# A change to a kernel

A Trainium2 kernel in Tile for eight cores. Each change is traced through the code before it is run; then its result is given, and at the end why.

## The inputs

From the reference program:

~~~python
D_MODEL = 2048
BATCH = 1
SEQ = 512
DEPTH = 1
CHUNK = 64
Q_BLOCK = 128
HEAD_DIM = 64
N_HEADS_DIFF = D_MODEL // (4 * HEAD_DIM)
N_HEADS_SB = D_MODEL // (4 * HEAD_DIM)
N_HEADS_CH = D_MODEL // (4 * HEAD_DIM)
DIFF_WIDTH = N_HEADS_DIFF * 2 * HEAD_DIM
SB_WIDTH = N_HEADS_SB * HEAD_DIM
CH_WIDTH = N_HEADS_CH * HEAD_DIM
MIX_WIDTH = DIFF_WIDTH + SB_WIDTH + CH_WIDTH
QKV_WIDTH = 3 * MIX_WIDTH
LEFT_CHUNKS = 8
BAND = (LEFT_CHUNKS + 1) * CHUNK
MAX_REL = 128
N_REL = (CHUNK - 1) + MAX_REL + 1
D_FF = 5632
CONV_WIDTH = 3
NORM_EPS = 1e-6
SUBLN_EPS = 1e-5
kernel_name = 'hybrid_chunk_causal_diff_sb_band_encoder'
_drawn_inputs = setup_float32
def setup_float32(seed: int = 0) -> dict:
    key = jax.random.key(0)
    ks = jax.random.split(key, 20)
    def nrm(k, shape, scale):
        return jax.random.normal(k, shape, jnp.float32) * scale
    def gain(k, shape):
        return 1.0 + nrm(k, shape, 0.05)
    return {
        'x': nrm(ks[0], (BATCH, SEQ, D_MODEL), 1.0),
        'attn_norm': gain(ks[1], (DEPTH, D_MODEL)),
        'w_qkv': nrm(ks[2], (DEPTH, D_MODEL, QKV_WIDTH), D_MODEL ** -0.5),
        'lambda_q1': nrm(ks[3], (DEPTH, HEAD_DIM), 0.1),
        'lambda_k1': nrm(ks[4], (DEPTH, HEAD_DIM), 0.1),
        'lambda_q2': nrm(ks[5], (DEPTH, HEAD_DIM), 0.1),
        'lambda_k2': nrm(ks[6], (DEPTH, HEAD_DIM), 0.1),
        'diff_subln': gain(ks[7], (DEPTH, 2 * HEAD_DIM)),
        'sb_norm': gain(ks[8], (DEPTH, N_HEADS_SB, HEAD_DIM)),
        'rel_bias': nrm(ks[9], (DEPTH, N_HEADS_CH, N_REL), 0.2),
        'ch_norm': gain(ks[10], (DEPTH, N_HEADS_CH, HEAD_DIM)),
        'w_o': nrm(ks[11], (DEPTH, MIX_WIDTH, D_MODEL), MIX_WIDTH ** -0.5),
        'ffn_norm': gain(ks[12], (DEPTH, D_MODEL)),
        'w_gate': nrm(ks[13], (DEPTH, D_MODEL, D_FF), D_MODEL ** -0.5),
        'w_up': nrm(ks[14], (DEPTH, D_MODEL, D_FF), D_MODEL ** -0.5),
        'conv_w': nrm(ks[15], (DEPTH, CONV_WIDTH, D_FF), CONV_WIDTH ** -0.5),
        'conv_b': nrm(ks[16], (DEPTH, D_FF), 0.02),
        'w_down': nrm(ks[17], (DEPTH, D_FF, D_MODEL), D_FF ** -0.5),
        'final_norm': gain(ks[18], (D_MODEL,)),
    }
def setup_float32(seed=0):
    import zlib
    import numpy as np
    out = dict(_drawn_inputs(seed))
    spreads = {}
    factors = {'lambda_q1': 4.379,
     'lambda_k1': 3.175,
     'lambda_q2': 64.0,
     'sb_norm': 2.939,
     'ch_norm': 2.73,
     'conv_b': 6.856,
     'diff_subln': 4.242,
     'ffn_norm': 3.115}
    for name, (base, spread) in spreads.items():
        noise = np.random.default_rng([zlib.crc32(name.encode()), seed]).standard_normal(out[name].shape)
        drawn = base * np.exp(spread * noise) if base else spread * noise
        out[name] = jnp.asarray(drawn.astype(out[name].dtype))
    for name, factor in factors.items():
        out[name] = (out[name] * factor).astype(out[name].dtype)
    return out
def setup_inputs():
    return {k: jnp.asarray(v).astype(jnp.bfloat16) for k, v in setup_float32(0).items()}
~~~

## The kernel

This version passes the check below.

~~~python
import numpy as np
import concourse.bass as bass
from concourse import mybir
BF = mybir.dt.bfloat16
F32 = mybir.dt.float32
ACT = mybir.ActivationFunctionType
ALU = mybir.AluOpType
AX = mybir.AxisListType
GROUPS = [list(range(8))]
CORES = ("core_a", "core_b", "hbm")
NEG = -30000.0
def input_shard_spec():
    return {
        "w_o": (None, None, CORES),
        "w_gate": (None, None, CORES),
        "w_up": (None, None, CORES),
        "w_down": (None, None, CORES),
        "conv_w": (None, None, CORES),
        "conv_b": (None, CORES),
        "sb_norm": (None, CORES, None),
        "ch_norm": (None, CORES, None),
        "rel_bias": (None, CORES, None),
        "ffn_norm": (None, CORES),
        "final_norm": (CORES,),
    }
def _alibi_table():
    p = np.arange(128)[:, None]
    j = np.arange(512)[None, :]
    dist = np.abs(p - j + 384).astype(np.float32)
    tab = np.stack([-(2.0 ** (-(h + 1))) * dist for h in range(8)]).astype(np.float32)
    mask = (j - 384) // 64 > p // 64
    tab = np.where(mask[None], np.float32(NEG), tab)
    return tab.reshape(8 * 128, 512)
def kernel(tc, ins, outs):
    nc = tc.nc
    PE, DVE, SC, PL, SP = nc.tensor, nc.vector, nc.scalar, nc.gpsimd, nc.sync
    pid = SP.partition_id()
    pid_g = PL.partition_id()
    out = outs[0][0]
    x = ins["x"][0]
    alibi_dram = nc.inline_tensor(_alibi_table(), name="alibi_table")
    relrow_dram = nc.dram_tensor("relrow_scratch", [1, 640], BF)
    SC.preload_act_table_set("natural_log_exp_and_others")
    P = tc.sbuf_pool(name="persist", bufs=1)
    pp = P.__enter__()
    psA_cm = tc.psum_pool(name="ps", bufs=1)
    ps = psA_cm.__enter__()
    def bankA(shape, dt=F32, name="pa"):
        return ps.tile(shape, dt, tag="A", bufs=3, name=name)
    def bankG(shape, dt=F32, name="pg"):
        return ps.tile(shape, dt, tag="G", bufs=4, name=name)
    wo = pp.tile([128, 16, 256], BF, name="wo")
    wgu = pp.tile([128, 16, 1408], BF, name="wgu")
    wd = pp.tile([128, 8, 5, 256], BF, name="wd")
    wd6 = pp.tile([64, 8, 256], BF, name="wd6")
    ygd = [pp.tile([128, 8, 256], BF, name=f"ygd{h}") for h in range(2)]
    ygs = [pp.tile([128, 8, 256], BF, name=f"ygs{h}") for h in range(2)]
    xg = [[pp.tile([128, 8, 256 + 4 * m], BF, name=f"xg{h}_{m}") for m in range(2)] for h in range(2)]
    x1T = pp.tile([128, 2, 512], BF, name="x1T")
    xsend = [[pp.tile([128, 256 + 4 * m], BF, name=f"xsend{h}_{m}") for m in range(2)] for h in range(2)]
    ph1_cm = tc.sbuf_pool(name="ph1", bufs=1)
    p1 = ph1_cm.__enter__()
    w1 = p1.tile([128, 16, 2, 3, 64], BF, name="w1")
    w2 = p1.tile([128, 16, 3, 128], BF, name="w2")
    wd_flat = wd[:].rearrange("p r t d -> p (r t d)")
    x0 = p1.tile([128, 2, 2048], BF, name="x0")
    xs = [x0[:], wd_flat[:, 0:4096].rearrange("p (b d) -> p b d", b=2)]
    hT = [p1.tile([128, 16, 256], BF, name=f"hT{h}") for h in range(2)]
    xcol = p1.tile([128, 4, 256], BF, name="xcol")
    ones_f = pp.tile([128, 128], F32, name="ones_f")
    DVE.memset(ones_f[:], 1.0)
    ident_f = pp.tile([128, 128], F32, name="ident_f")
    PL.affine_select(out=ident_f[:], in_=ones_f[:], pattern=[[-1, 128]], compare_op=ALU.is_equal, fill=0.0, base=0, channel_multiplier=1)
    ident = pp.tile([128, 128], BF, name="ident")
    DVE.tensor_copy(ident[:], ident_f[:])
    anti = pp.tile([128, 128], BF, name="anti")
    PL.affine_select(out=anti[:], in_=ones_f[:], pattern=[[1, 128]], compare_op=ALU.is_equal, fill=0.0, base=-127, channel_multiplier=1)
    anti96 = pp.tile([96, 96], BF, name="anti96")
    PL.affine_select(out=anti96[:], in_=ones_f[0:96, 0:96], pattern=[[1, 96]], compare_op=ALU.is_equal, fill=0.0, base=-95, channel_multiplier=1)
    nones = pp.tile([128, 128], BF, name="nones")
    DVE.memset(nones[:], -1.0)
    negU = pp.tile([128, 128], BF, name="negU")
    PL.affine_select(out=negU[:], in_=nones[:], pattern=[[-1, 128]], compare_op=ALU.is_ge, fill=0.0, base=0, channel_multiplier=1)
    ones_b = pp.tile([128, 128], BF, name="ones_b")
    DVE.memset(ones_b[:], 1.0)
    ones_d = pp.tile([128, 128], BF, name="ones_d")
    DVE.memset(ones_d[:], 1.0 / 128)
    ones_s = pp.tile([128, 128], BF, name="ones_s")
    DVE.memset(ones_s[:], 0.0)
    DVE.memset(ones_s[0:64, 0:64], 1.0 / 64)
    DVE.memset(ones_s[64:128, 64:128], 1.0 / 64)
    onec = pp.tile([128, 1], BF, name="onec")
    DVE.memset(onec[:], 1.0)
    nhalf = pp.tile([128, 2], F32, name="nhalf")
    DVE.memset(nhalf[:], -0.5)
    eps6 = pp.tile([128, 1], F32, name="eps6")
    DVE.memset(eps6[:], 1e-6)
    eps5 = pp.tile([128, 1], F32, name="eps5")
    DVE.memset(eps5[:], 1e-5)
    def load_x(h, c):
        SP.dma_start(
            out=xs[h][:, :, c * 512:(c + 1) * 512],
            in_=x[h * 256:(h + 1) * 256, c * 512:(c + 1) * 512].rearrange("(b p) d -> p b d", p=128),
        )
    wq = ins["w_qkv"][0]
    wq1 = wq[:, 3072:6144].rearrange("(k p) (s c) -> p k s c", p=128, c=512)
    wq2 = wq[:, 0:3072].rearrange("(k p) (s c) -> p k s c", p=128, c=1024)
    def load_w1(c):
        for k in range(4 * c, 4 * c + 4):
            SP.dma_start(out=w1[:, k].rearrange("p t s c -> p (t s) c"), in_=wq1[:, k, :, bass.ds(pid * 64, 64)])
    def load_w2(c):
        for k in range(4 * c, 4 * c + 4):
            SP.dma_start(out=w2[:, k], in_=wq2[:, k, :, bass.ds(pid * 128, 128)])
    grow = pp.tile([16, 128], BF, name="grow")
    SC.dma_start(out=grow[:], in_=ins["attn_norm"][0].rearrange("(k p) -> k p", p=128))
    relb = pp.tile([2, 96], BF, name="relb")
    SC.dma_start(out=relb[:], in_=ins["rel_bias"][0, 0].rearrange("(a p) -> a p", p=96))
    for c in range(4):
        load_x(0, c)
    for c in range(4):
        load_w1(c)
    for c in range(4):
        load_x(1, c)
    for c in range(4):
        load_w2(c)
    alibi = pp.tile([128, 512], BF, name="alibi")
    PL.dma_start(out=alibi[:], in_=alibi_dram[bass.ds(pid_g * 128, 128), :])
    prow = pp.tile([31, 128], BF, name="prow")
    DVE.memset(prow[:], 0.0)
    PL.dma_start(out=prow[2:3, :], in_=ins["diff_subln"][0:1, :])
    PL.dma_start(out=prow[3:4, 0:64], in_=ins["sb_norm"][0, 0:1, :])
    PL.dma_start(out=prow[3:4, 64:128], in_=ins["ch_norm"][0, 0:1, :])
    lamv = pp.tile([128, 4, 64], BF, name="lamv")
    for i, n in enumerate(("lambda_q1", "lambda_k1", "lambda_q2", "lambda_k2")):
        PL.dma_start(out=lamv[:, i, :], in_=ins[n][0:1, :].broadcast_to([128, 64]))
    PL.dma_start(out=prow[4:6, :], in_=ins["ffn_norm"][0].rearrange("(a p) -> a p", p=128))
    for j in range(4):
        cv = ins["conv_w"][0, j, :] if j < 3 else ins["conv_b"][0, :]
        PL.dma_start(out=prow[6 + 5 * j:11 + 5 * j, :], in_=cv[0:640].rearrange("(t p) -> t p", p=128))
    PL.dma_start(out=prow[26:29, 0:64], in_=ins["conv_w"][0, :, 640:704])
    PL.dma_start(out=prow[29:30, 0:64], in_=ins["conv_b"][0:1, 640:704])
    gfin = pp.tile([128, 256], BF, name="gfin")
    PL.dma_start(out=gfin[:], in_=ins["final_norm"].rearrange("(o d) -> o d", o=1).broadcast_to([128, 256]))
    gcol_p = bankG([128, 16], BF, name="gcol_p")
    PE.transpose(gcol_p[:], grow[:], ident[0:16, 0:16])
    gcol_f = pp.tile([128, 16], F32, name="gcol_f")
    DVE.tensor_copy(gcol_f[:], gcol_p[:])
    def cw(j, t, m):
        c = 6 + 5 * j + t if t < 5 else 26 + j
        return prm[0:m, c:c + 1]
    prm = pp.tile([128, 32], F32, name="prm")
    neglam = pp.tile([128, 1], F32, name="neglam")
    gy_f = pp.tile([128, 2], F32, name="gy_f")
    gffn_f = prm[:, 4:6]
    def parameters(after, after2):
        prm_p = bankG([128, 32], BF, name="prm_p")
        tp_ = PE.transpose(prm_p[:, 0:31], prow[:], ident[0:31, 0:31])
        tc.add_manual_dep(tp_.ins, after.ins.name, mybir.DependencyInfo(mybir.DependencyClass.NoSync, mybir.DependencyReason.DATA), reason="order")
        DVE.tensor_copy(prm[:, 0:31], prm_p[:, 0:31])
        lam2 = pp.tile([128, 2, 64], F32, name="lam2")
        l2 = DVE.tensor_tensor(lam2[:], lamv[:, 0:4:2, :], lamv[:, 1:4:2, :], ALU.mult)
        tc.add_manual_dep(l2.ins, after2.ins.name, mybir.DependencyInfo(mybir.DependencyClass.NoSync, mybir.DependencyReason.DATA), reason="order")
        lams = pp.tile([128, 2], F32, name="lams")
        DVE.tensor_reduce(lams[:], lam2[:], AX.X, ALU.add)
        lame = pp.tile([128, 2], F32, name="lame")
        SC.activation(lame[:], lams[:], ACT.Exp)
        DVE.tensor_tensor(neglam[:], lame[:, 1:2], lame[:, 0:1], ALU.subtract)
        DVE.tensor_scalar(neglam[:], neglam[:], -0.2, None, ALU.add)
        DVE.tensor_scalar(gy_f[:, 0:1], prm[:, 2:3], 0.8, None, ALU.mult)
        DVE.tensor_copy(gy_f[:, 1:2], prm[:, 3:4])
    qbc = p1.tile([128, 2, 512], BF, name="qbc")
    qa = p1.tile([128, 2, 512], BF, name="qa")
    for q in (qbc, qa):
        DVE.memset(q[64:128, 0, :], 0.0)
        DVE.memset(q[0:64, 1, :], 0.0)
    kbc = p1.tile([128, 512], BF, name="kbc")
    ka = p1.tile([128, 512], BF, name="ka")
    vbc = p1.tile([128, 4, 2, 64], BF, name="vbc")
    va = p1.tile([128, 4, 128], BF, name="va")
    rb2 = [p1.tile([128, 256], F32, name=f"rb{h}") for h in range(2)]
    rst = [p1.tile([128, 2], F32, name=f"rst{h}") for h in range(2)]
    def broadcast_rows(pool, r, dst):
        rh = pool.tile([128, 2], BF, name="rh", tag="rh", bufs=1)
        DVE.tensor_copy(rh[:], r[:])
        parts = pool.tile([128, 2, 2], F32, name="rpt", tag="rpt", bufs=1)
        DVE.tensor_copy(parts[:, 0, :], rh[:])
        DVE.tensor_tensor(parts[:, 1, :], r[:], rh[:], ALU.subtract)
        dg = pool.tile([128, 2, 2, 128], BF, name="dgr", tag="dgr", bufs=1)
        for l in range(2):
            for b in range(2):
                DVE.tensor_scalar(dg[:, l, b, :], ident[:], parts[:, l, b:b + 1], None, ALU.mult)
        rp = bankG([128, 256], name="rp")
        for l in range(2):
            PE.matmul(rp[:], ones_b[:], dg[:, l].rearrange("p b c -> p (b c)"), start=l == 0, stop=l == 1)
        DVE.tensor_copy(dst[:], rp[:])
    def rms_x(h):
        ssq = p1.tile([128, 2], F32, name=f"ssq{h}")
        for b in range(2):
            SC.activation(wd_flat[:, 4096 + b * 2048:6144 + b * 2048], xs[h][:, b, :], ACT.Square, accum_out=ssq[:, b:b + 1])
        lg = p1.tile([128, 2], F32, name=f"lg{h}")
        SC.activation(lg[:], ssq[:], ACT.Ln, scale=1.0 / 2048, bias=eps6[:])
        SC.activation(rst[h][:], lg[:], ACT.Exp, scale=-0.5)
        broadcast_rows(p1, rst[h], rb2[h])
    def transpose_chunk(h, c):
        tp = ps.tile([128, 4, 256], BF, tag="T", bufs=1, name="tp")
        for j in range(4):
            for b in range(2):
                PE.transpose(tp[:, j, b * 128:(b + 1) * 128], xs[h][:, b, (4 * c + j) * 128:(4 * c + j + 1) * 128], ident[:])
        DVE.tensor_tensor(hT[h][:, 4 * c:4 * c + 4, :], tp[:], gcol_f[:, 4 * c:4 * c + 4].unsqueeze(2).broadcast_to([128, 4, 256]), ALU.mult)
    def qk_chunk(h, g, c, qk):
        for k in range(4 * c, 4 * c + 4):
            if g == 1:
                lq, lk = (w1[:, k, t, 0:2].rearrange("p s c -> p (s c)") for t in range(2))
            else:
                lq, lk = w2[:, k, 0, :], w2[:, k, 1, :]
            st, sp = k == 0, k == 15
            PE.matmul(qk[:, 0, :], lq, hT[h][:, k, :], start=st, stop=sp, skip_group_check=True)
            last = PE.matmul(qk[:, 1, :], lk, hT[h][:, k, :], start=False, stop=sp, skip_group_check=True)
        return last
    def v_chunk(h, g, c, vv):
        for k in range(4 * c, 4 * c + 4):
            rv = w1[:, k, :, 2, :] if g == 1 else w2[:, k, 2, :]
            for b in range(2):
                PE.matmul(vv[:, 2 * h + b, :], hT[h][:, k, b * 128:(b + 1) * 128], rv, start=k == 0 and b == 0 and h == 0, stop=k == 15, skip_group_check=True)
    def qkv_evac(h, g, qk, vv):
        q, kk, v = (qbc, kbc, vbc) if g == 1 else (qa, ka, va)
        cs = slice(h * 256, h * 256 + 256)
        lo, hi = slice(0, 64), slice(64, 128)
        DVE.scalar_tensor_tensor(q[lo, 0, cs], qk[lo, 0, :], 0.125, rb2[h][lo], ALU.mult, ALU.mult)
        if g == 1:
            DVE.tensor_tensor(kk[lo, cs], qk[hi, 0, :], rb2[h][hi], ALU.mult)
            DVE.scalar_tensor_tensor(q[hi, 1, cs], qk[lo, 1, :], 0.125, rb2[h][lo], ALU.mult, ALU.mult)
            d = DVE.tensor_tensor(kk[hi, cs], qk[hi, 1, :], rb2[h][hi], ALU.mult)
        else:
            DVE.scalar_tensor_tensor(q[hi, 1, cs], qk[hi, 0, :], 0.125, rb2[h][hi], ALU.mult, ALU.mult)
            d = DVE.tensor_tensor(kk[:, cs], qk[:, 1, :], rb2[h][:], ALU.mult)
        for b in range(2):
            o = v[:, 2 * h + b]
            if g == 1:
                o = o.rearrange("p s c -> p (s c)")
            SC.activation(o, vv[:, 2 * h + b, :], ACT.Copy, scale=rst[h][:, b:b + 1])
        return d
    def qkv_tiles():
        return bankA([128, 2, 256], name="qk")
    def v_tile():
        return bankA([128, 4, 128], name="vv")
    def band_table():
        relc = pp.tile([96, 2], BF, name="relc")
        relc_p = bankG([96, 2], BF, name="relc_p")
        PE.transpose(relc_p[:], relb[:], ident[0:2, 0:2])
        DVE.tensor_copy(relc[:], relc_p[:])
        relp = bankG([1, 192], name="relp")
        PE.matmul(relp[:, 0:96], relc[:, 1:2], anti96[:], start=True, stop=True)
        PE.matmul(relp[:, 96:192], relc[:, 0:1], anti96[:], start=False, stop=True, skip_group_check=True)
        relrow = pp.tile([1, 640], BF, name="relrow")
        DVE.memset(relrow[:], 1.0)
        DVE.tensor_copy(relrow[:, 383:575], relp[:])
        DVE.tensor_scalar(relrow[:, 0:383], relrow[:, 0:383], relrow[:, 383:384], None, ALU.mult)
        DVE.tensor_scalar(relrow[:, 575:640], relrow[:, 575:640], relrow[:, 574:575], None, ALU.mult)
        SC.dma_start(out=relrow_dram[:, :], in_=relrow[:])
        band = pp.tile([128, 512], BF, name="band")
        src = relrow_dram[0:1, 0:512]
        SC.dma_start(out=band[:], in_=bass.AP(src.tensor, src.offset, [[1, 128], [1, 512]]))
        PL.memset(band[64:128, 448:512], NEG)
        return band
    def stick_breaking(h, oT):
        blocks = [(0, 256), (1, 128)] if h == 0 else [(0, 256), (1, 256), (2, 256), (3, 128)]
        tiles = [blocks[i:i + 2] for i in range(0, len(blocks), 2)]
        where = {}
        zs, sps = [], []
        for ti, bl in enumerate(tiles):
            W = sum(w for _, w in bl)
            z = bankG([128, W], name="z")
            off = 0
            for i, (kb, w) in enumerate(bl):
                PE.matmul(z[:, off:off + w], kbc[:, kb * 128:(kb + 1) * 128], qbc[:, 0, h * 256 + 256 - w:h * 256 + 256], start=i == 0, stop=True, skip_group_check=True)
                where[kb] = (ti, off, w)
                off += w
            zs.append(z)
        for ti, bl in enumerate(tiles):
            W = sum(w for _, w in bl)
            e = p1.tile([128, 512], F32, name="sbe", tag="sbe", bufs=2)
            DVE.tensor_scalar(e[:, :W], zs[ti][:], 40.0, None, ALU.min)
            SC.activation(e[:, :W], e[:, :W], ACT.Exp)
            SC.activation(e[:, :W], e[:, :W], ACT.Ln, bias=1.0)
            sp = p1.tile([128, 512], BF, name="sbsp", tag="sbsp", bufs=2)
            DVE.tensor_tensor(sp[:, :W], zs[ti][:], e[:, :W], ALU.max)
            sps.append(sp)
        def diag_off(kb):
            return where[kb][1] + (128 if kb == 2 * h + 1 and where[kb][2] == 256 else 0)
        def mask(t, kb):
            d = t[:, diag_off(kb):diag_off(kb) + 128]
            PL.affine_select(out=d, in_=d, pattern=[[1, 128]], compare_op=ALU.is_gt, fill=0.0, base=0, channel_multiplier=-1)
        for kb in (2 * h, 2 * h + 1):
            mask(sps[where[kb][0]], kb)
        for kb, w in blocks:
            ti, off, _ = where[kb]
            PE.matmul(zs[ti][:, off:off + w], negU[:], sps[ti][:, off:off + w], start=False, stop=True, skip_group_check=True)
            for kb2, w2_ in blocks[kb + 1:]:
                t2, o2, _ = where[kb2]
                PE.matmul(zs[ti][:, off + w - w2_:off + w], nones[:], sps[t2][:, o2:o2 + w2_], start=False, stop=True, skip_group_check=True)
        aas = []
        for ti, bl in enumerate(tiles):
            W = sum(w for _, w in bl)
            a = p1.tile([128, 512], BF, name="sba", tag="sba", bufs=2)
            SC.activation(a[:, :W], zs[ti][:], ACT.Exp)
            aas.append(a)
        for kb in (2 * h, 2 * h + 1):
            mask(aas[where[kb][0]], kb)
        for n, (kb, w) in enumerate(blocks):
            ti, off, _ = where[kb]
            PE.matmul(oT[0:64, 256 - w:256], vbc[:, kb, 0, :], aas[ti][:, off:off + w], start=n == 0, stop=n == len(blocks) - 1, skip_group_check=True)
    def softmax_block(i, maps, table, flipm, kk, name, bank=bankG):
        W = (i + 1) * 128
        nm = len(maps)
        negm = p1.tile([128, 2], F32, name=name + "m", tag=name + "m", bufs=2)
        ls = p1.tile([128, 2], F32, name=name + "l", tag=name + "l", bufs=2)
        e = p1.tile([128, nm, 512], BF, name=name + "e", tag=name + "e", bufs=2)
        joint = nm * W <= 512
        banks = bank if isinstance(bank, (list, tuple)) else [bank] * nm
        if joint:
            s = banks[0]([128, nm, W], name="s")
            tiles = [(s, m) for m in range(nm)]
        else:
            tiles = [(banks[m]([128, 1, W], name="s"), 0) for m in range(nm)]
        pt = tiles[0][0][:].rearrange("p m w -> p (m w)")[:, 0:W]
        dg = p1.tile([128, 2, 128], BF, name=name + "d", tag=name + "d", bufs=2)
        pts = p1.tile([128, 512], BF, name=name + "p", tag=name + "p", bufs=2)
        def scores():
            for m, q in enumerate(maps):
                s, j = tiles[m]
                PE.matmul(s[:, j, :], q[:, i * 128:(i + 1) * 128], kk[:, 0:W], start=j == 0, stop=False, skip_group_check=True)
                PE.matmul(s[:, j, :], flipm[:], table[:, 384 - i * 128:512], start=False, stop=True, skip_group_check=True)
                if not joint:
                    DVE.tensor_reduce(negm[:, m:m + 1], s[:, 0, :], AX.X, ALU.max, negate=True)
            if joint:
                DVE.tensor_reduce(negm[:, 0:nm], tiles[0][0][:], AX.X, ALU.max, negate=True)
            for m in range(nm):
                s, j = tiles[m]
                SC.activation(e[:, m, :W], s[:, j, :], ACT.Exp, bias=negm[:, m:m + 1], accum_out=ls[:, m:m + 1])
            rl = p1.tile([128, 2], F32, name=name + "r", tag=name + "r", bufs=2)
            DVE.reciprocal(rl[:, 0:nm], ls[:, 0:nm])
            if nm == 2:
                DVE.tensor_tensor(rl[:, 1:2], rl[:, 1:2], neglam[:], ALU.mult)
            for m in range(nm):
                DVE.tensor_scalar(dg[:, m, :], ident[:], rl[:, m:m + 1], None, ALU.mult)
        def normalise():
            first = True
            for kb in range(i + 1):
                for m in range(nm):
                    PE.matmul(pt[:, kb * 128:(kb + 1) * 128], e[:, m, kb * 128:(kb + 1) * 128], dg[:, m, :], start=first, stop=True, skip_group_check=True)
                    first = False
            if nm == 2:
                DVE.tensor_copy(pts[:, :W], pt)
            else:
                SC.activation(pts[:, :W], pt, ACT.Copy)
        return scores, normalise, pts
    def band_attention(h, oT):
        for i in (2 * h, 2 * h + 1):
            scores, normalise, pts = softmax_block(i, [qbc[:, 1, :]], band, anti, kbc, "c")
            scores()
            normalise()
            o = (i % 2) * 128
            for kb in range(i + 1):
                PE.matmul(oT[64:128, o:o + 128], vbc[:, kb, 1, :], pts[:, kb * 128:(kb + 1) * 128], start=kb == 0 and i % 2 == 0, stop=kb == i, skip_group_check=True)
    def diff_block(i, oT, bank):
        scores, normalise, pts = softmax_block(i, [qa[:, 0, :], qa[:, 1, :]], alibi, ident, ka, "a", bank)
        def values():
            o = (i % 2) * 128
            for kb in range(i + 1):
                PE.matmul(oT[:, o:o + 128], va[:, kb, :], pts[:, kb * 128:(kb + 1) * 128], start=kb == 0 and i % 2 == 0, stop=kb == i, skip_group_check=True)
        return scores, normalise, values
    def head_norm(oT, ones, eps, g, ysend):
        sq = p1.tile([128, 256], BF, name="sq", tag="sq", bufs=2)
        SC.activation(sq[:], oT[:], ACT.Square)
        ss = bankG([128, 256], name="ss")
        PE.matmul(ss[:], ones[:], sq[:], start=True, stop=True)
        r = p1.tile([128, 256], F32, name="rr", tag="rr", bufs=1)
        SC.activation(r[:], ss[:], ACT.Ln, bias=eps[:])
        SC.activation(r[:], r[:], ACT.Exp, scale=-0.5)
        DVE.scalar_tensor_tensor(ysend[:], oT[:], g, r[:], ALU.mult, ALU.mult)
    korder = list(range(0, 16, 2)) + list(range(1, 16, 2))
    def ffn_matmul(h, t):
        gu = bankA([128, 2, 256], name="gu")
        for n, k in enumerate(korder):
            xk = xg[h][k % 2][:, k // 2, 0:256]
            if t < 5:
                for i in range(2):
                    PE.matmul(gu[:, i, :], wgu[:, k, i * 768 + t * 128:i * 768 + (t + 1) * 128], xk, start=n == 0 and i == 0, stop=n == 15, skip_group_check=True)
            else:
                PE.matmul(gu[:, 0, :], wgu[:, k, 640:768], xk, start=n == 0, stop=n == 15)
        return gu
    ys_d = [p1.tile([128, 256], BF, name=f"ysd{h}") for h in range(2)]
    ys_s = [p1.tile([128, 256], BF, name=f"yss{h}") for h in range(2)]
    with tc.collective(replica_groups=GROUPS, shared_outs=[t[:] for t in ygd + ygs + xg[0] + xg[1]], sems=8) as cc:
        def send(dst, src, sem):
            inc = cc.remote_dma_broadcast_einops(dst[:], src[:], remote_sem=sem, repeat="R p f -> S p R f")
            cc.wait_inc(sem, inc, acquire=[dst[:]])
        class OutProj:
            def __init__(self, h):
                self.h = h
                self.sq = p1.tile([128, 2, 256], BF, name="sqx", tag="sqx", bufs=1)
                self.xo = [bankG([128, 256], name="xo") for _ in range(2)]
            def residual(self, m):
                for b in range(2):
                    PE.matmul(self.xo[m][:, b * 128:(b + 1) * 128], xcol[:, 2 * self.h + b, m * 128:(m + 1) * 128], ident[:], start=b == 0, stop=False, skip_group_check=True)
            def heads(self, m, diff):
                src, base = (ygd, 0) if diff else (ygs, 8)
                for r in range(8):
                    PE.matmul(self.xo[m][:], wo[:, base + r, m * 128:(m + 1) * 128], src[self.h][:, r, :], start=False, stop=diff and r == 7, skip_group_check=True)
            def done(self, m):
                h, xo = self.h, self.xo[m]
                DVE.tensor_scalar(xsend[h][m][:, 0:256], xo[:], gffn_f[:, m:m + 1], None, ALU.mult)
                if m == 0:
                    send(xg[h][0], xsend[h][0], cc.sems[4 + 2 * h])
                SC.activation(self.sq[:, m, :], xo[:], ACT.Square)
                SC.activation(x1T[:, m, h * 256:h * 256 + 256], xo[:], ACT.Copy)
            def sumsq(self):
                h = self.h
                s1 = bankG([128, 2], name="s1")
                for m in range(2):
                    for b in range(2):
                        PE.matmul(s1[:, b:b + 1], self.sq[:, m, b * 128:(b + 1) * 128], onec[:], start=b == 0 and m == 0, stop=m == 1, skip_group_check=True)
                DVE.tensor_copy(xsend[h][1][:, 256:258], s1[:])
                DVE.tensor_tensor(xsend[h][1][:, 258:260], s1[:], xsend[h][1][:, 256:258], ALU.subtract)
                send(xg[h][1], xsend[h][1], cc.sems[5 + 2 * h])
        qk1, vv1 = qkv_tiles(), v_tile()
        transpose_chunk(0, 0)
        band = band_table()
        for c in range(1, 4):
            transpose_chunk(0, c)
        for c in range(4):
            last = qk_chunk(0, 1, c, qk1)
            v_chunk(0, 1, c, vv1)
        rms_x(0)
        parameters(last, qkv_evac(0, 1, qk1, vv1))
        paced = []
        def pace(d, n=3):
            if len(paced) >= n:
                tc.add_manual_dep(d.ins, paced[-n].ins.name, mybir.DependencyInfo(mybir.DependencyClass.Sync, mybir.DependencyReason.DATA), reason="pace")
            paced.append(d)
        SP.dma_start(out=xcol[:], in_=x[:, bass.ds(pid * 256, 256)].rearrange("(b p) d -> p b d", p=128))
        wo_d = ins["w_o"][0]
        SP.dma_start(out=wo[:, 0:8, :], in_=wo_d[0:1024, :].rearrange("(r p) d -> p r d", p=128))
        SP.dma_start(out=wo[0:64, 8:16, :], in_=wo_d[1024:1536, :].rearrange("(r p) d -> p r d", p=64))
        SP.dma_start(out=wo[64:128, 8:16, :], in_=wo_d[1536:2048, :].rearrange("(r p) d -> p r d", p=64))
        for c in range(8):
            rows, ks = slice(c * 256, (c + 1) * 256), slice(2 * c, 2 * c + 2)
            pace(SP.dma_start(out=wgu[:, ks, 0:704], in_=ins["w_gate"][0, rows, :].rearrange("(k p) f -> p k f", p=128)))
            pace(SP.dma_start(out=wgu[:, ks, 768:1408], in_=ins["w_up"][0, rows, 0:640].rearrange("(k p) f -> p k f", p=128)))
            pace(SP.dma_start(out=wgu[:, ks, 704:768], in_=ins["w_up"][0, rows, 640:704].rearrange("(k p) f -> p k f", p=128)))
        oTd = [None, None]
        oTs = [None, None]
        def attention_sc(h):
            oTs[h] = bankG([128, 256], name="oTs")
            stick_breaking(h, oTs[h])
            band_attention(h, oTs[h])
            head_norm(oTs[h], ones_s, eps6, gy_f[:, 1:2], ys_s[h])
            send(ygs[h], ys_s[h], cc.sems[2 * h])
        def attention_d(h):
            oTd[h] = ps.tile([128, 256], F32, tag="T", bufs=1, name="oTd")
            for i in (2 * h, 2 * h + 1):
                for step in diff_block(i, oTd[h], bankA):
                    step()
            head_norm(oTd[h], ones_d, eps5, gy_f[:, 0:1], ys_d[h])
            send(ygd[h], ys_d[h], cc.sems[2 * h + 1])
        qk3 = qkv_tiles()
        for c in range(4):
            transpose_chunk(1, c)
            qk_chunk(1, 1, c, qk3)
        rms_x(1)
        attention_sc(0)
        for c in range(4):
            v_chunk(1, 1, c, vv1)
        qkv_evac(1, 1, qk3, vv1)
        wdd = ins["w_down"][0].rearrange("(r f) d -> r f d", r=8)
        for r in range(8):
            pace(SP.dma_start(out=wd[:, r], in_=wdd[r, 0:640, :].rearrange("(t p) d -> p t d", p=128)))
        pace(SP.dma_start(out=wd6[:], in_=wdd[:, 640:704, :].rearrange("r p d -> p r d")))
        attention_sc(1)
        qk2, vv2 = qkv_tiles(), v_tile()
        for c in range(4):
            qk_chunk(0, 2, c, qk2)
        for c in range(4):
            v_chunk(0, 2, c, vv2)
        qkv_evac(0, 2, qk2, vv2)
        attention_d(0)
        qk4 = qkv_tiles()
        for c in range(4):
            qk_chunk(1, 2, c, qk4)
            v_chunk(1, 2, c, vv2)
        qkv_evac(1, 2, qk4, vv2)
        with tc.manual_schedule(engines={mybir.EngineType.PE}):
            oTd[1] = ps.tile([128, 256], F32, tag="T", bufs=1, name="oTd")
            o0 = OutProj(0)
            for m in range(2):
                o0.residual(m)
            o0.heads(0, False)
            sc2, nm2, vl2 = diff_block(2, oTd[1], [bankA, bankA])
            sc3, nm3, vl3 = diff_block(3, oTd[1], [bankA, bankG])
            sc2()
            sc3()
            o0.heads(1, False)
            nm2()
            o0.heads(0, True)
            o0.done(0)
            vl2()
            nm3()
            o0.heads(1, True)
            o0.done(1)
            vl3()
            o0.sumsq()
            o1 = OutProj(1)
            for m in range(2):
                o1.residual(m)
            o1.heads(0, False)
            head_norm(oTd[1], ones_d, eps5, gy_f[:, 0:1], ys_d[1])
            send(ygd[1], ys_d[1], cc.sems[3])
            o1.heads(1, False)
            gus = [ffn_matmul(0, 0)]
            o1.heads(0, True)
            o1.done(0)
            o1.heads(1, True)
            o1.done(1)
            o1.sumsq()
    ph1_cm.__exit__(None, None, None)
    ph2_cm = tc.sbuf_pool(name="ph2", bufs=1, reuse_waits="tile")
    p2 = ph2_cm.__enter__()
    actg = [[p2.tile([128 if t < 5 else 64, 8, 256], BF, name=f"ag{h}_{t}") for t in range(6)] for h in range(2)]
    og = [p2.tile([128, 8, 258], BF, name=f"og{i}") for i in range(4)]
    with tc.collective(replica_groups=GROUPS, shared_outs=[t[:] for a in actg for t in a] + [t[:] for t in og], sems=16) as cc:
        def send2(dst, src, sem):
            inc = cc.remote_dma_broadcast_einops(dst[:], src[:], remote_sem=sem, repeat="R p f -> S p R f")
            cc.wait_inc(sem, inc, acquire=[dst[:]])
        rbx = [p2.tile([128, 256], F32, name=f"rbx{h}") for h in range(2)]
        halo = [p2.tile([128, 2], BF, name=f"halo{t}") for t in range(6)]
        def rms_x1(h):
            st = p2.tile([128, 2], F32, name="st", tag="st", bufs=2)
            DVE.tensor_reduce(st[:], xg[h][1][:, :, 256:260].rearrange("p r (l b) -> p b r l", b=2), AX.XY, ALU.add)
            DVE.tensor_scalar(st[:], st[:], 1.0 / 2048, 1e-6, ALU.mult, ALU.add)
            PL.tensor_tensor(st[:], st[:], nhalf[:], ALU.pow)
            broadcast_rows(p2, st, rbx[h])
        def ffn_act(h, t, gu):
            m = 128 if t < 5 else 64
            g = p2.tile([128, 2, 258], BF, name="gs", tag="gs", bufs=3)
            if h == 0:
                DVE.memset(g[0:m, 0, 0:2], 0.0)
            else:
                DVE.tensor_copy(g[0:m, 0, 0:2], halo[t][0:m, :])
            if t < 5:
                DVE.tensor_tensor(g[:, :, 2:258], gu[:], rbx[h][:].unsqueeze(1).broadcast_to([128, 2, 256]), ALU.mult)
            else:
                DVE.tensor_tensor(g[0:64, 0, 2:258], gu[0:64, 0, :], rbx[h][0:64], ALU.mult)
                DVE.tensor_tensor(g[0:64, 1, 2:258], gu[64:128, 0, :], rbx[h][64:128], ALU.mult)
            if h == 0:
                DVE.tensor_copy(halo[t][0:m, :], g[0:m, 0, 256:258])
            c = p2.tile([128, 256], BF, name="cs", tag="cs", bufs=3)
            DVE.tensor_scalar(c[0:m], g[0:m, 0, 2:258], cw(2, t, m), None, ALU.mult)
            DVE.scalar_tensor_tensor(c[0:m], g[0:m, 0, 1:257], cw(1, t, m), c[0:m], ALU.mult, ALU.add)
            DVE.scalar_tensor_tensor(c[0:m], g[0:m, 0, 0:256], cw(0, t, m), c[0:m], ALU.mult, ALU.add)
            s = p2.tile([128, 256], BF, name="ss", tag="ss", bufs=3)
            SC.activation(s[0:m], c[0:m], ACT.Silu, bias=cw(3, t, m))
            a = p2.tile([128, 256], BF, name="as", tag="as", bufs=6)
            DVE.tensor_tensor(a[0:m], s[0:m], g[0:m, 1, 2:258], ALU.mult)
            send2(actg[h][t], a[0:m], cc.sems[h * 6 + t])
        def down_tile(i):
            h, b = i // 2, i % 2
            cs = slice(b * 128, b * 128 + 128)
            dn = bankA([128, 256], name="dn")
            first = True
            for t in range(5):
                for r in range(8):
                    PE.matmul(dn[:], actg[h][t][:, r, cs], wd[:, r, t, :], start=first, stop=False)
                    first = False
            for m in range(2):
                PE.matmul(dn[:, m * 128:(m + 1) * 128], x1T[:, m, i * 128:(i + 1) * 128], ident[:], start=False, stop=False, skip_group_check=True)
            for r in range(8):
                PE.matmul(dn[:], actg[h][5][:, r, cs], wd6[:, r, :], start=False, stop=r == 7)
            os_ = p2.tile([128, 258], BF, name="os", tag="os", bufs=2)
            jk = p2.tile([128, 256], BF, name="jk", tag="jk", bufs=2)
            sf = p2.tile([128, 1], F32, name="sf", tag="sf", bufs=2)
            SC.activation(jk[:], dn[:], ACT.Square, accum_out=sf[:])
            DVE.tensor_copy(os_[:, 256:257], sf[:])
            DVE.tensor_tensor(os_[:, 257:258], sf[:], os_[:, 256:257], ALU.subtract)
            DVE.tensor_tensor(os_[:, 0:256], dn[:], gfin[:], ALU.mult)
            send2(og[i], os_, cc.sems[12 + i])
        def final_tile(i):
            st = p2.tile([128, 1], F32, name="fst", tag="fst", bufs=2)
            DVE.tensor_reduce(st[:], og[i][:, :, 256:258], AX.XY, ALU.add)
            DVE.tensor_scalar(st[:], st[:], 1.0 / 2048, 1e-6, ALU.mult, ALU.add)
            PL.tensor_tensor(st[:], st[:], nhalf[:, 0:1], ALU.pow)
            o = p2.tile([128, 8, 256], BF, name="fo", tag="fo", bufs=2)
            DVE.tensor_scalar(o[:, 0:5, :], og[i][:, 0:5, 0:256], st[:], None, ALU.mult)
            SC.activation(o[:, 5:8, :], og[i][:, 5:8, 0:256], ACT.Copy, scale=st[:])
            SP.dma_start(out=out[i * 128:(i + 1) * 128, :], in_=o[:].rearrange("p r d -> p (r d)"))
        with tc.manual_schedule():
            tiles = [(h, t) for h in range(2) for t in range(6)]
            for n, ht in enumerate(tiles):
                if n + 1 < len(tiles):
                    gus.append(ffn_matmul(*tiles[n + 1]))
                if n in (0, 2):
                    rms_x1(n // 2)
                ffn_act(*ht, gus[n])
            for i in range(4):
                down_tile(i)
                if i:
                    final_tile(i - 1)
            final_tile(3)
    ph2_cm.__exit__(None, None, None)
    psA_cm.__exit__(None, None, None)
    P.__exit__(None, None, None)
~~~

## The check

Each version is built for the chip and then run in the instruction-level simulator with its race detector on. The run must end, and the outputs must be finite and agree with the reference within bounds. A version can fail by a data race, a semaphore race, a deadlock, NaN or inf, wrong values, a read of memory that it has not written, or a refusal by the build. The simulator fills memory that was never written with NaN and refuses most reads of bytes that still belong to an earlier tile. Tile gives a tile its slot at its first write; tiles of one tag take their slots in the order in which the code first writes them, while other ready work may be reordered; a deadlock over slots is found when the kernel is built.

## Change 1, to the kernel above

~~~diff
--- before.py
+++ after.py
@@ -117,10 +117,9 @@
     SC.dma_start(out=relb[:], in_=ins["rel_bias"][0, 0].rearrange("(a p) -> a p", p=96))
     for c in range(4):
         load_x(0, c)
+        load_x(1, c)
     for c in range(4):
         load_w1(c)
-    for c in range(4):
-        load_x(1, c)
     for c in range(4):
         load_w2(c)
     alibi = pp.tile([128, 512], BF, name="alibi")
@@ -177,7 +176,7 @@
     ka = p1.tile([128, 512], BF, name="ka")
     vbc = p1.tile([128, 4, 2, 64], BF, name="vbc")
     va = p1.tile([128, 4, 128], BF, name="va")
-    rb2 = [p1.tile([128, 256], F32, name=f"rb{h}") for h in range(2)]
+    rb2 = [pp.tile([128, 256], F32, name=f"rb{h}") for h in range(2)]
     rst = [p1.tile([128, 2], F32, name=f"rst{h}") for h in range(2)]
     def broadcast_rows(pool, r, dst):
         rh = pool.tile([128, 2], BF, name="rh", tag="rh", bufs=1)
@@ -202,7 +201,7 @@
         SC.activation(rst[h][:], lg[:], ACT.Exp, scale=-0.5)
         broadcast_rows(p1, rst[h], rb2[h])
     def transpose_chunk(h, c):
-        tp = ps.tile([128, 4, 256], BF, tag="T", bufs=1, name="tp")
+        tp = bankG([128, 4, 256], BF, name="tp")
         for j in range(4):
             for b in range(2):
                 PE.transpose(tp[:, j, b * 128:(b + 1) * 128], xs[h][:, b, (4 * c + j) * 128:(4 * c + j + 1) * 128], ident[:])
@@ -390,6 +389,12 @@
             else:
                 PE.matmul(gu[:, 0, :], wgu[:, k, 640:768], xk, start=n == 0, stop=n == 15)
         return gu
+    def rms_x1(h, pool):
+        st = pool.tile([128, 2], F32, name="st", tag="st", bufs=2)
+        DVE.tensor_reduce(st[:], xg[h][1][:, :, 256:260].rearrange("p r (l b) -> p b r l", b=2), AX.XY, ALU.add)
+        DVE.tensor_scalar(st[:], st[:], 1.0 / 2048, 1e-6, ALU.mult, ALU.add)
+        PL.tensor_tensor(st[:], st[:], nhalf[:], ALU.pow)
+        broadcast_rows(pool, st, rb2[h])
     ys_d = [p1.tile([128, 256], BF, name=f"ysd{h}") for h in range(2)]
     ys_s = [p1.tile([128, 256], BF, name=f"yss{h}") for h in range(2)]
     with tc.collective(replica_groups=GROUPS, shared_outs=[t[:] for t in ygd + ygs + xg[0] + xg[1]], sems=8) as cc:
@@ -424,16 +429,21 @@
                 DVE.tensor_copy(xsend[h][1][:, 256:258], s1[:])
                 DVE.tensor_tensor(xsend[h][1][:, 258:260], s1[:], xsend[h][1][:, 256:258], ALU.subtract)
                 send(xg[h][1], xsend[h][1], cc.sems[5 + 2 * h])
-        qk1, vv1 = qkv_tiles(), v_tile()
+        qk1, qk3, vv1 = qkv_tiles(), qkv_tiles(), v_tile()
         transpose_chunk(0, 0)
+        transpose_chunk(1, 0)
         band = band_table()
         for c in range(1, 4):
             transpose_chunk(0, c)
+            transpose_chunk(1, c)
+        rms_x(0)
+        rms_x(1)
         for c in range(4):
-            last = qk_chunk(0, 1, c, qk1)
+            qk_chunk(0, 1, c, qk1)
+            last = qk_chunk(1, 1, c, qk3)
             v_chunk(0, 1, c, vv1)
-        rms_x(0)
-        parameters(last, qkv_evac(0, 1, qk1, vv1))
+            v_chunk(1, 1, c, vv1)
+        qkv_evac(0, 1, qk1, vv1)
         paced = []
         def pace(d, n=3):
             if len(paced) >= n:
@@ -464,15 +474,8 @@
                     step()
             head_norm(oTd[h], ones_d, eps5, gy_f[:, 0:1], ys_d[h])
             send(ygd[h], ys_d[h], cc.sems[2 * h + 1])
-        qk3 = qkv_tiles()
-        for c in range(4):
-            transpose_chunk(1, c)
-            qk_chunk(1, 1, c, qk3)
-        rms_x(1)
+        parameters(last, qkv_evac(1, 1, qk3, vv1))
         attention_sc(0)
-        for c in range(4):
-            v_chunk(1, 1, c, vv1)
-        qkv_evac(1, 1, qk3, vv1)
         wdd = ins["w_down"][0].rearrange("(r f) d -> r f d", r=8)
         for r in range(8):
             pace(SP.dma_start(out=wd[:, r], in_=wdd[r, 0:640, :].rearrange("(t p) d -> p t d", p=128)))
@@ -518,10 +521,12 @@
             send(ygd[1], ys_d[1], cc.sems[3])
             o1.heads(1, False)
             gus = [ffn_matmul(0, 0)]
+            rms_x1(0, p1)
             o1.heads(0, True)
             o1.done(0)
             o1.heads(1, True)
             o1.done(1)
+            gus.append(ffn_matmul(0, 1))
             o1.sumsq()
     ph1_cm.__exit__(None, None, None)
     ph2_cm = tc.sbuf_pool(name="ph2", bufs=1, reuse_waits="tile")
@@ -532,14 +537,7 @@
         def send2(dst, src, sem):
             inc = cc.remote_dma_broadcast_einops(dst[:], src[:], remote_sem=sem, repeat="R p f -> S p R f")
             cc.wait_inc(sem, inc, acquire=[dst[:]])
-        rbx = [p2.tile([128, 256], F32, name=f"rbx{h}") for h in range(2)]
         halo = [p2.tile([128, 2], BF, name=f"halo{t}") for t in range(6)]
-        def rms_x1(h):
-            st = p2.tile([128, 2], F32, name="st", tag="st", bufs=2)
-            DVE.tensor_reduce(st[:], xg[h][1][:, :, 256:260].rearrange("p r (l b) -> p b r l", b=2), AX.XY, ALU.add)
-            DVE.tensor_scalar(st[:], st[:], 1.0 / 2048, 1e-6, ALU.mult, ALU.add)
-            PL.tensor_tensor(st[:], st[:], nhalf[:], ALU.pow)
-            broadcast_rows(p2, st, rbx[h])
         def ffn_act(h, t, gu):
             m = 128 if t < 5 else 64
             g = p2.tile([128, 2, 258], BF, name="gs", tag="gs", bufs=3)
@@ -548,10 +546,10 @@
             else:
                 DVE.tensor_copy(g[0:m, 0, 0:2], halo[t][0:m, :])
             if t < 5:
-                DVE.tensor_tensor(g[:, :, 2:258], gu[:], rbx[h][:].unsqueeze(1).broadcast_to([128, 2, 256]), ALU.mult)
+                DVE.tensor_tensor(g[:, :, 2:258], gu[:], rb2[h][:].unsqueeze(1).broadcast_to([128, 2, 256]), ALU.mult)
             else:
-                DVE.tensor_tensor(g[0:64, 0, 2:258], gu[0:64, 0, :], rbx[h][0:64], ALU.mult)
-                DVE.tensor_tensor(g[0:64, 1, 2:258], gu[64:128, 0, :], rbx[h][64:128], ALU.mult)
+                DVE.tensor_tensor(g[0:64, 0, 2:258], gu[0:64, 0, :], rb2[h][0:64], ALU.mult)
+                DVE.tensor_tensor(g[0:64, 1, 2:258], gu[64:128, 0, :], rb2[h][64:128], ALU.mult)
             if h == 0:
                 DVE.tensor_copy(halo[t][0:m, :], g[0:m, 0, 256:258])
             c = p2.tile([128, 256], BF, name="cs", tag="cs", bufs=3)
@@ -596,10 +594,10 @@
         with tc.manual_schedule():
             tiles = [(h, t) for h in range(2) for t in range(6)]
             for n, ht in enumerate(tiles):
-                if n + 1 < len(tiles):
-                    gus.append(ffn_matmul(*tiles[n + 1]))
-                if n in (0, 2):
-                    rms_x1(n // 2)
+                if n + 2 < len(tiles):
+                    gus.append(ffn_matmul(*tiles[n + 2]))
+                if n == 2:
+                    rms_x1(1, p2)
                 ffn_act(*ht, gus[n])
             for i in range(4):
                 down_tile(i)
~~~

### Trace

1. The hunks, in order.
 - Load order: `load_x(1, c)` now follows each `load_x(0, c)`, ahead of `load_w1`.
 - `rb2` moves from pool `p1` to `pp` (2 x 1024 bytes per partition).
 - `transpose_chunk` takes `tp` from tag G (4 banks) in place of tag T (1 bank).
 - A new `rms_x1(h, pool)` writes `rb2[h]`, with tag `st` in the given pool.
 - `qk1, qk3, vv1` are created together on tag A. Both halves are transposed, `rms_x(0)` and `rms_x(1)` follow, and the g=1 projections of both halves are interleaved.
 - `parameters` moves after `qkv_evac(1, 1, qk3, vv1)`, just before `attention_sc(0)`.
 - In the PE manual region, `rms_x1(0, p1)` follows `ffn_matmul(0, 0)`, and `ffn_matmul(0, 1)` precedes `o1.sumsq()`.
 - `rbx` and the old `rms_x1` go; `ffn_act` reads `rb2[h]`.
 - The last loop looks two tiles ahead and calls `rms_x1(1, p2)` at n=2.

2. Loads. `xs[1]` is `wd_flat[:, 0:4096]`; the junk output of `rms_x` is `wd_flat[:, 4096:8192]`. `wd` has 8·5·256 = 10240 elements, so both fit without overlap. Could the w_down DMA land before x is consumed? The `wd[:, r]` loads are written after both `rms_x` calls and all transposes, on the same tile `wd`, so they carry the dependency. Closed.

3. Space, since pools change.
 - `pp` before: wo 8192, wgu 45056, wd 20480, wd6 4096, yg 16384, xg 16512, x1T 2048, xsend 2112, constants and parameters 9056; sum 123936. After: 125984.
 - `p1` after: w1, w2, x0, hT, xcol 51200; q, k, v 8192; rst, rh, rpt, dgr, ssq, lg 1280; sbe, sbsp, sba 8192; softmax tags 12672; sq, rr, ys, sqx 5120; st 64; sum 86720. Total in phase 1: 212704.
 - `p2` before: actg 49152, og 16512, rbx 2048, halo 192, st, rh, rpt, dgr 1152, gs 3168, cs and ss 3072, as 3072, os, jk, sf, fst 2240, fo 8192; sum 88800. Phase 2 before: 123936 + 88800 = 212736. After: 125984 + 86752 = 212736.
 The Trainium skill's SBUF page gives about 208 KiB usable. Phase 1 stays slightly below that, and below the phase 2 total, which is unchanged. It fits.

4. The G tag early on. `tp` is [128, 4, 256] BF, 4·256·2 = 2048 bytes: one bank. First-write order is gcol_p, tp(0,0), tp(1,0), relc_p, relp, six more tp, rp, rp, prm_p, then the attention tiles. Can a slot wait on a later tile? Each tp is released by its DVE multiply into `hT`, which needs `gcol_f`, written from gcol_p earlier. relp is released by the copy into `relrow`; each rp by the copy into `rb2`. None needs a later G tile. Tag T now serves `oTd` only, and `oTd[1]` follows head_norm's reads of `oTd[0]`. No cycle.

5. The A tag: qk1, qk3, vv1 fill three banks. Next come qk2 and vv2, whose first writes follow both evacuations; then s for i=0 and i=1 and qk4, each able to take a released bank. In the manual region sc2 takes two A and sc3 one, after qk2, vv2 and qk4 are evacuated. Closed.

6. Accumulation bits in vv1. The one start is `start=k == 0 and b == 0 and h == 0`. At c=0, `v_chunk(0,1,0)` issues it at k=0, clearing the bank; h=0 b=1 finds clear bits and overwrites. `v_chunk(1,1,0)` comes next: columns of slots 2 and 3 are clear, so k=0 overwrites and k=1..3 add. c=1..3 add with no start. Does interleaving place an h=1 write before the start? The code issues h=0 first, and hT[1] chunk 0 is produced after hT[0] chunk 0. The Trainium skill's PSUM page says the clear covers the whole bank and matmul writes land in issue order, so each partial sum survives. qk1 and qk3 have separate banks. Closed.

7. Producers for the evacuations. `rb2[0]`, `rst[0]`, `rb2[1]` and `rst[1]` are written by the two `rms_x` calls before either evacuation. The single-buffer tags rh, rpt and dgr pass from h=0 to h=1 once the first rp matmuls have read dgr. Both halves of `vbc` and `kbc` are complete before `attention_sc(0)`, so no key block is unwritten.

8. `parameters(last, qkv_evac(1, 1, ...))`. `last` is the final matmul of qk_chunk(1,1,3); the NoSync edges point from later to earlier work on PE and on DVE. `gy_f` and `neglam` are first read in `attention_sc(0)` and `attention_d(0)`, both after. `parameters` still evaluates once, and no dependency goes backwards.

9. `rms_x1(0, p1)` overwrites `rb2[0]`. Its earlier readers are qkv_evac(0,1) and qkv_evac(0,2), both earlier in the code on DVE, and tile tracking orders the rewrite behind them. Who wrote `xg[0][1][:, :, 256:260]`? `o0.sumsq()` fills xsend columns 256:260 and sends them; `acquire=[dst[:]]` covers the tile. Could PE block the send on which its rp depends? The s1 matmuls of `o0.sumsq` precede o1 on PE, and ffn_matmul(0,0), which also reads the received tile, already sits before rp. No cycle across cores.

10. G in the manual region: o0.xo0, xo1, sc3's G, s1, o1.xo0, o1.xo1, ss, rp, s1. o1.xo0 and o1.xo1 can use the banks freed by `o0.done`; ss can use sc3's, freed after its exp; rp can use the first s1's, freed after DVE reads it; the last s1 can use that of ss or rp. Four live at most, and none waits on a later tile.

11. Look-ahead of two. At entry gus holds tiles 0 and 1. n=0 writes tile 2 in the third A bank. n=1 writes tile 3, needing tile 0's bank, freed by ffn_act n=0, earlier on every engine. n=4 writes tile 6, the first h=1 tile, with tile 3's bank. n=9 writes tile 11; n=10 and 11 add nothing. Indices reach gus[11]. `down_tile` then reuses the banks. `rms_x1(1, p2)` at n=2 replaces `rb2[1]` before its first ffn use at n=6. `rb2[0]` is in `pp`, so closing ph1 leaves it valid.

12. The p1 tiles of the late `rms_x1(0, p1)` may lie under `actg` or `og`. `reuse_waits="tile"` and the collective's shared outputs tie reuse to releases of those tiles; all their accesses precede the second collective. Engines remain legal: PL touches only SBUF, and DVE takes one PSUM input. The `rb2[h][64:128]` read pairs with PSUM `gu`, not with a second SBUF input.

13. Weighing: no step leaves a fault. The riskiest new access is the rewrite of `rb2[0]` in phase 1, closed by its placement in `pp` and by qkv_evac(0, 2) preceding it. The interleaved vv1 group is next, closed by the single start. The forecast is that the check passes, with residual doubt over scheduling and memory reuse not visible in the lines.

Verdict before the run: it passes the check (chance of passing: 87 in 100).

### Result

The version passed the check.

## Why change 1 passed

A near version read memory that it had not written, or went out of bounds:

~~~text
concourse.bass_interp.WorkerFailure: Worker process crashed during simulation: 1 (exit code 1), 2 (exit code 1), 3 (exit code 1), 4 (exit code 1), 5 (exit code 1), 6 (exit code 1), 7 (exit code 1), 8 (exit code 1)
Worker 1 raised RuntimeError: Attempt to read data for sbuf tensor gy_f_232 (id: 52) accessed memory that's uninitialized
(The other workers' errors are in this exception's `raised`, and on stderr.)
~~~

From that version to this one:

~~~diff
--- before.py
+++ after.py
@@ -475,6 +475,6 @@
             head_norm(oTd[h], ones_d, eps5, gy_f[:, 0:1], ys_d[h])
             send(ygd[h], ys_d[h], cc.sems[2 * h + 1])
+        parameters(last, qkv_evac(1, 1, qk3, vv1))
         attention_sc(0)
-        parameters(last, qkv_evac(1, 1, qk3, vv1))
         wdd = ins["w_down"][0].rearrange("(r f) d -> r f d", r=8)
         for r in range(8):
~~~

The near version broke at the moved call. Change 1 removes `parameters(last, qkv_evac(0, 1, qk1, vv1))` and puts `parameters(last, qkv_evac(1, 1, qk3, vv1))` directly before `attention_sc(0)`. The only writes of `gy_f` are inside `parameters`: `gy_f[:, 0:1]` from `prm[:, 2:3]` and `gy_f[:, 1:2]` from `prm[:, 3:4]`. The first read is in `attention_sc(0)`, where `head_norm(oTs[h], ones_s, eps6, gy_f[:, 1:2], ys_s[h])` passes it as the scalar of a DVE `scalar_tensor_tensor`.

The near version has the two lines the other way round. The read is then traced before any write exists, so there is no producer to wait for, and the simulator stops with `gy_f_232` "uninitialized". The rule comes from the code and the message: Tile takes a read-after-write dependency only from a write that the code has already traced, so a later write cannot feed an earlier read.

`neglam`, also written in `parameters`, is first read in `attention_d(0)`, later in both versions. The moved evacuation of the second half is not what the message shows: `attention_sc(0)` uses key blocks 0 and 1 and query columns 0 to 255, which `qkv_evac(0, 1, qk1, vv1)` writes.

The trace in hindsight. The forecast was right. Step 8 decided it: it places the first reads of `gy_f` and `neglam` after `parameters`, and the near version breaks exactly that for `gy_f`. The byte totals of step 3 recount to 212704 and 212736 against about 208 KiB, and the bank order of steps 10 and 11 recounts as written.

Step 13 ranked the `rb2[0]` rewrite and the `vv1` group as riskiest, whereas the near version failed at the order step 8 had closed briefly. Step 6 leaned on the order in which the scheduler would issue the `vv1` matmuls, and step 12 on how `reuse_waits="tile"` works inside. The pass settles both doubts for the simulator only; a chip was not run.

To carry over. When a call that computes shared parameters is moved, list every tile it writes and check that the call still stands before the first function that reads any of them, including reads made through a helper's argument such as `gy_f[:, 1:2]`.
